# A change to a kernel

A Trainium2 kernel in raw Bass. Each change is traced through the code before it is run; then its result is given, and at the end why.

## The inputs

From the reference program:

~~~python
D_MODEL = 1024
BATCH = 1
SEQ = 512
DEPTH = 2
NORM_EPS = 1e-6
N_BUCKETS = 32
MAX_DISTANCE = 128
N_ATTN_HEADS = 8
SSM_HEADS = 8
SSM_HEAD_DIM = 64
SSM_D_INNER = SSM_HEADS * SSM_HEAD_DIM
SSM_GROUPS = 2
SSM_STATE = 128
SSM_CONV = 4
SSM_CHUNK = 128
SSM_CONV_CH = SSM_D_INNER + 2 * SSM_GROUPS * SSM_STATE
DSA_HEADS = N_ATTN_HEADS
DSA_HEAD_DIM = 64
IDX_HEADS = 4
IDX_DIM = 64
DSA_TOPK = 256
DSA_Q_BLOCK = 128
EVEN_SPLITS = (SSM_D_INNER, SSM_CONV_CH, SSM_HEADS, DSA_HEADS * DSA_HEAD_DIM, DSA_HEAD_DIM, DSA_HEAD_DIM, IDX_HEADS * IDX_DIM, IDX_DIM, IDX_HEADS)
EVEN_COLS = sum(EVEN_SPLITS)
EVEN_MIX = SSM_D_INNER + DSA_HEADS * DSA_HEAD_DIM
NSA_HEADS = N_ATTN_HEADS
NSA_KV_GROUPS = 2
NSA_HEAD_DIM = 128
NSA_KV_DIM = NSA_KV_GROUPS * NSA_HEAD_DIM
CMP_BLOCK = 32
CMP_STRIDE = 16
SEL_BLOCK = 64
SEL_TOPN = 16
WINDOW = 512
NSA_Q_BLOCK = 32
ODD_SPLITS = (NSA_HEADS * NSA_HEAD_DIM,) + (NSA_KV_DIM,) * 6 + (3 * NSA_HEADS,)
ODD_COLS = sum(ODD_SPLITS)
~~~

The reference program's inputs, by name, type and shape:

~~~text
x: float32 [1, 512, 1024]
rel_bias: float32 [32, 8]
attn_norm: float32 [2, 1024]
ffn_norm: float32 [2, 1024]
even_w_in: float32 [1, 1024, 2508]
even_conv_w: float32 [1, 4, 1024]
even_conv_b: float32 [1, 1024]
even_dt_bias: float32 [1, 8]
even_a_log: float32 [1, 8]
even_d_skip: float32 [1, 8]
even_ssm_norm: float32 [1, 512]
even_q_norm: float32 [1, 64]
even_k_norm: float32 [1, 64]
even_w_out: float32 [1, 1024, 1024]
odd_w_in: float32 [1, 1024, 2584]
odd_q_norm: float32 [1, 128]
odd_kc_norm: float32 [1, 128]
odd_ks_norm: float32 [1, 128]
odd_kw_norm: float32 [1, 128]
odd_cmp_pos_k: float32 [1, 32, 128]
odd_cmp_pos_v: float32 [1, 32, 128]
odd_cmp_k_w1: float32 [1, 4096, 128]
odd_cmp_k_w2: float32 [1, 128, 128]
odd_cmp_v_w1: float32 [1, 4096, 128]
odd_cmp_v_w2: float32 [1, 128, 128]
odd_w_out: float32 [1, 1024, 1024]
moe_router_group: float32 [2, 1024, 4]
moe_router_expert: float32 [2, 4, 1024, 8]
moe_w_gate: float32 [2, 32, 1024, 512]
moe_w_up: float32 [2, 32, 1024, 512]
moe_w_down: float32 [2, 32, 512, 1024]
~~~

## The kernel

This version passes the check below. Parts that the changes do not touch are left out, as marked.

~~~python
from contextlib import ExitStack, contextmanager
import numpy as np
import concourse.bass as bass
from concourse import mybir
F32 = mybir.dt.float32
BF16 = mybir.dt.bfloat16
I32 = mybir.dt.int32
ALU = mybir.AluOpType
ACT = mybir.ActivationFunctionType
AX = mybir.AxisListType
P = 128
SEQ, DM = 512, 1024
NT = SEQ // P
KD = DM // P
EPS = 1e-6
NEG = -1e30
CLAMP = 1e20
TAKEN = -3e38
NB, HEADS = 32, 8
BIAS_W = 2 * SEQ
TW = SEQ + P * (NT - 1)
SH, SD, SN, SG = 8, 64, 128, 2
# ... lines 23 to 40 left out
OG, OD = 2, 128
# ... lines 42 to 49 left out
MG, EPG = 4, 8
NE = MG * EPG
FF = 512
NA = 2 * SEQ
CAP = 64
AWAY = 1000
NX = (NA - 1) // (CAP + 1)
NBLK = NE + NX
ROWS = NBLK * CAP
NR = MG + NE
FH = FF // 2
EW = 2 * KD * FF + (FF // P) * DM
RING = 3
TRIPS = NE // RING
MORE = SEQ // CAP - 1
O_RING = 0
O_X = RING * EW
O_HT = O_X + NT * DM
O_ROWS = O_HT + KD * SEQ
# ... lines 69 to 85 left out
class Chain:
    def __init__(self, eng, sem):
        self.eng, self.sem, self.n, self.term = eng, sem, 0, None
# ... lines 89 to 95 left out
    def loose(self, ins):
        self.n += 1
        ins.then_inc(self.sem, 1)
# ... lines 99 to 117 left out
def past(name):
    return COUNTS_ON[name][1] if name in COUNTS_ON else 0
# ... lines 120 to 122 left out
    def sb(self, name, shape, dt=F32):
        return self.ctx.enter_context(self.nc.sbuf_tensor(name, shape, dt))
# ... lines 125 to 129 left out
def bcast_rows(ap, n, parts=P):
    return bass.AP(ap.tensor, ap.offset, [[0, parts], [1, n]])
def split(ap, *dims):
    names = "abcd"[:len(dims)]
    return ap.rearrange(f"p ({' '.join(names)}) -> p {' '.join(names)}", **dict(zip(names, dims)))
def build(nc, ins, out):
    ctx = ExitStack()
    with ctx:
        ctx.enter_context(nc.allow_non_contiguous_dma(reason="small parameters, channels onto partitions"))
        env = Env(nc, ctx)
        sb, S = env.sb, env.s
        dram = lambda name, shape: nc.dram_tensor(name, shape, F32, kind="Internal").ap()
        arena = sb("arena", [P, ARENA])
        bank = [ctx.enter_context(nc.psum_tensor(f"bank{n}", [P, 512], F32)) for n in range(8)]
        def at(off, *dims):
            n = int(np.prod(dims))
            return split(arena[:, off:off + n], *dims) if len(dims) > 1 else arena[:, off:off + n]
        bias_row_d = dram("bias_row_d", [HEADS, BIAS_W])
        y_d = [dram(f"y_d{n}", [2 * NA, 512]) for n in range(2)]
        ident = sb("ident", [P, P])
# ... lines 150 to 154 left out
        score_base = sb("score_base", [P, SEQ])
        minus1 = sb("minus1", [P, 3])
        nhalf = sb("nhalf", [P, 36])
# ... lines 158 to 164 left out
        gain = sb("gain", [P, DM])
        ss = sb("ss", [P, NT])
        rstd = sb("rstd", [P, NT])
        def half_of(ap):
            return ap.bitcast(BF16)
        HB = DM // 2
# ... lines 171 to 186 stand in the diff
            for i in range(NT):
                x_ready(act, i)
                nc.scalar.activation(rows[:, i, :], xt[:, i, :], ACT.Square,
# ... lines 190 to 201 stand in the diff
            nc.vector.scalar_tensor_tensor(rows[:, i, :], xt[:, i, :], rstd[:, i:i + 1], gain[:], ALU.mult,
                                           ALU.mult).then_inc(S("norm_row"), 1)
# ... lines 204 to 206 left out
        def turn_pe(pe, tag, src, ready, then=None):
            for i in range(NT + 1):
# ... lines 209 to 213 left out
                for half in range(2):
                    if i >= 2:
                        pe.wait_ge(S(f"turn_out{half}"), NT * TURN[tag] + i - 1)
# ... lines 217 to 219 left out
                    mm.then_inc(S("turned"), 1)
                if then and i >= 1:
                    then(i - 1)
        def turn_evac(eng, tag, dst, i, half):
            eng.wait_ge(S("turned"), 2 * NT * TURN[tag] + 2 * i + half + 1)
            d = dst[:, 4 * half:4 * half + 4, i * P:(i + 1) * P]
            b = split(bank[(2 * i + half) % 4][:, :], 4, P)
            ins_ = nc.vector.tensor_copy(d, b) if half else nc.scalar.activation(d, b, ACT.Copy)
            ins_.then_inc(S(f"turn_out{half}"), 1)
        def turned(eng, tag):
            eng.wait_ge(S("turn_out0"), NT * (TURN[tag] + 1))
            eng.wait_ge(S("turn_out1"), NT * (TURN[tag] + 1))
        TILE_PAIRS = ((0, NT - 1), tuple(range(1, NT - 1)))
        TILES = [i for pair in TILE_PAIRS for i in pair]
        score_bank = [bank[0], bank[1], bank[6], bank[7]]
        class Attention:
# ... lines 236 to 290 left out
            def turn(self, pe, u):
                if u["n"] - 2 in self.by_n:
                    self.copied(pe, self.by_n[u["n"] - 2])
                b = bank[2 + u["n"] % 2]
                if "m" in u:
                    pe.wait_ge(self.sem("ex"), u["a"] + 1)
                    for kt, w in self.tiles(u):
                        mm = nc.tensor.transpose(b[0:w, kt * P:(kt + 1) * P],
                                                 self.p[:, u["a"] % 4, kt * P:kt * P + w], ident[:])
                else:
                    self.finished(pe, u["needs"])
                    if u["ready"]:
                        pe.wait_ge(*u["ready"])
                    for k in range(4):
                        mm = nc.tensor.transpose(b[:, k * P:(k + 1) * P], u["src"][:, k * P:(k + 1) * P], ident[:])
                mm.then_inc(self.sem("tr"), 1)
# ... lines 307 to 328 left out
            def copy_out(self, eng, u):
                eng.wait_ge(self.sem("tr"), u["n"] + 1)
                b = bank[2 + u["n"] % 2]
                if "m" in u:
                    if u["a"] - 2 >= self.base["a"]:
                        eng.wait_ge(self.sem("pv"), u["a"] - 1)
                    w, nk = min(P, u["L"]), len(self.tiles(u))
                    d, s_ = self.pT[0:w, u["a"] % 2, 0:nk, :], split(b[0:w, 0:nk * P], nk, P)
                else:
                    d, s_ = u["dst"], split(b[:, :], 4, P)
                ins_ = nc.scalar.activation(d, s_, ACT.Copy) if u["copy"] == "act" else nc.vector.tensor_copy(d, s_)
                ins_.then_inc(self.sem(f"copied_{u['copy']}"), 1)
            def act(self, act):
                for t in range(len(self.all) + 2):
                    if t >= 2 and self.all[t - 2]["copy"] == "act":
                        self.copy_out(act, self.all[t - 2])
                    if t < len(self.seq) and "m" in self.seq[t]:
# ... lines 346 to 350 left out
                        nc.scalar.activation(p, p, ACT.Exp, bias=self.negm[:, u["a"] % 4:u["a"] % 4 + 1], scale=-1.0,
                                             accum_out=self.sums[:, u["m"] % 4, u["b"]:u["b"] + 1]).then_inc(self.sem("ex"), 1)
            def dve(self, dve, link):
                N = len(self.seq)
                for t in range(N + 5):
                    if t < N and "m" in self.seq[t]:
# ... lines 357 to 361 left out
                        ins_ = nc.vector.tensor_tensor_reduce(
                            out=self.p[:, u["a"] % 4, 0:L], in0=score_bank[u["a"] % 4][:, 0:L], in1=u["bias"],
                            scale=-1.0, scalar=3e38, op0=ALU.add, op1=ALU.min, accum_out=negm)
                        if u.get("clamp"):
                            link(ins_)
                            ins_ = nc.vector.tensor_scalar(negm, negm, CLAMP, None, ALU.min)
                        ins_.then_inc(self.sem("lg"), 1)
# ... lines 369 to 378 left out
            def pool(self, pool):
                for u in self.seq:
                    if u.get("b") == self.NB - 1:
# ... lines 382 to 392 stand in the diff
            nt = f"m{L}n"
            att.scored(pe, att.after["a"] - 1)
            def project(half, i):
# ... lines 396 to 400 left out
                if n >= 4:
                    pe.wait_ge(S(f"{tag}_add"), past(f"{tag}_add") + n - 3)
                for k in range(KD):
# ... lines 404 to 464 stand in the diff
            for half in range(2):
                for i in range(NT):
                    n = half * NT + i
                    dve.wait_ge(S(f"{tag}_mm"), past(f"{tag}_mm") + n + 1)
# ... lines 469 to 504 stand in the diff
        xtok = at(e0, NT, DI)
        btok = at(e0 + NT * DI, NT, SG * SN)
# ... lines 507 to 542 left out
        relb = sb("relb", [NB + 1, HEADS])
        conv_w = sb("conv_w", [P, TAPS, CT])
        conv_b = sb("conv_b", [P, CT])
# ... lines 546 to 554 stand in the diff
        EV_CHUNKS = [[(C_IQ, EVEN_COLS - C_IQ)], [(C_XBC, 512)], [(C_XBC + 512, 512)], [(C_Z, DI)], [(C_Q, HEADS * HD)]]
        W_TOK = IH * ID + ID
# ... lines 557 to 568 left out
        def even_sp(sp):
            for i in range(NT):
                sp.dma_start(xt[:, i, :], ins["x"][0, i * P:(i + 1) * P, :]).then_inc(S("x_in"), 16)
            sp.dma_start(gain[:], bcast_rows(ins["attn_norm"][0, :], DM)).then_inc(S("gain_in"), 16)
# ... lines 573 to 577 left out
            sp.dma_start(relb[0:NB, :], ins["rel_bias"]).then_inc(S("table_in"), 16)
            sp.dma_start(table[0:NB + 1, :], ins["bucket_table"]).then_inc(S("table_in"), 16)
            load_chunk(sp, 1, EV_CHUNKS, w_in, ew, "ep", CHUNK_JOBS)
            sp.dma_start(conv_b[:], ins["even_conv_b"][0].rearrange("(c p) -> p c", p=P)).then_inc(S("par_in"), 16)
# ... lines 582 to 879 left out
        def even_pool(pool):
# ... lines 881 to 914 left out
            for c in range(CT):
                pool.wait_ge(S("taps"), TAPS * (c + 1))
                for k in range(1, TAPS):
                    ins_ = g_.tensor_tensor(xbcS[:, c, :], xbcS[:, c, :], tap[c % 2][:, k - 1, :], ALU.add)
# ... lines 919 to 939 left out
        def even_dve(dve, link):
# ... lines 941 to 974 left out
            v_.tensor_tensor(to_end[:], alast[:], acum[:], ALU.subtract).then_inc(S("acum"), 1)
# ... lines 976 to 991 left out
            def ssm_row(i):
                dve.wait_ge(S("y_rstd"), i + 1)
                for g in range(SG):
                    cs = slice(g * 256, (g + 1) * 256)
                    ins_ = v_.scalar_tensor_tensor(rows_m[:, 0, i, cs], y_t[:, cs], ssg[:, g:g + 1], ssm_gain[:, cs],
# ... lines 997 to 1059 left out
        def mix_turn(tile, half, src, dst, needs, copy, ready=None):
# ... lines 1061 to 1097 left out
        assert o0 <= O_OW and 6 * SEQ <= 2 * OG * CB * NC
        ow = [at(O_OW + n * KD * 512, KD, 512) for n in range(3)]
# ... lines 1100 to 1106 stand in the diff
        qk_gain = sb("qk_gain", [P, 4])
        posT = sb("posT", [P, 2, CB])
# ... lines 1109 to 1115 left out
        def odd_sp(sp):
            sp.wait_ge(S("m_x"), 2 * NT)
            for n, name in enumerate(("odd_cmp_k_w1", "odd_cmp_v_w1")):
                sp.dma_start(cw1[n], ins[name][0].rearrange("(r d) h -> d r h", d=OD)).then_inc(S(f"cw1_in{n}"), 16)
            for n, name in enumerate(("odd_q_norm", "odd_ks_norm", "odd_kw_norm", "odd_kc_norm")):
                sp.dma_start(qk_gain[:, n:n + 1], ins[name][0].rearrange("(p c) -> p c", c=1)).then_inc(S("opar_in"), 16)
            for n, name in enumerate(("odd_cmp_pos_k", "odd_cmp_pos_v")):
                sp.dma_start(posT[:, n, :], ins[name][0].rearrange("r d -> d r")).then_inc(S("opar_in"), 16)
            for n, name in enumerate(("odd_cmp_k_w2", "odd_cmp_v_w2")):
                sp.dma_start(cw2[:, n, :], ins[name][0]).then_inc(S("opar_in"), 16)
# ... lines 1126 to 1130 left out
            sp.dma_start(o_wo[1], ins["odd_w_out"][0, :, 512:1024].rearrange("(k p) c -> p k c", p=P)).then_inc(S("oo_w1"), 16)
# ... lines 1132 to 1282 left out
        def odd_dve(dve, link):
            v_ = nc.vector
            norm_turns(dve, "n2")
            for i in range(NT):
                dve.wait_ge(S("op_ev"), past("op_ev") + K_K + i + 1)
                for q in range(2):
                    k_ = krows[:, q, i, :]
                    link(v_.tensor_tensor(ojunk, k_, k_, ALU.mult))
                    ins_ = v_.tensor_reduce(oss[:, i, HEADS + 2 * q:HEADS + 2 * q + 2], split(ojunk, OG, OD), AX.X, ALU.add)
# ... lines 1292 to 1339 left out
        def odd_weigh(a, pool, u):
# ... lines 1341 to 1343 left out
            nc.gpsimd.tensor_tensor(c_, c_, minus1[:], ALU.pow).then_inc(S("recip"), 1)
# ... lines 1345 to 1364 left out
        odd_att = Attention("oa", O_ORDER, odd_branches,
                            {**{18 + n: [odd_turn(TILES[n // 2], n % 2)] for n in range(4)},
                             26: [odd_turn(TILES[2], 0)], 27: [odd_turn(TILES[3], 0)],
# ... lines 1368 to 1390 stand in the diff
        oh_g = at(r0, NT, MG); r0 += NT * MG
        es = at(r0, NT, EPG); r0 += NT * EPG
        oh_e = at(r0, 2, NT, EPG); r0 += 2 * NT * EPG
# ... lines 1394 to 1425 stand in the diff
        def down_weights(sp, t, layer, e, u):
            src = ins["moe_w_down"][layer, bass.ds(e, 1)].rearrange("e (h p j) d -> p (e h) (j d)", h=2, j=2)
            sp.dma_start(wd[u].rearrange("p (h j) d -> p h (j d)", h=2), src).then_inc(S(f"{t}_wd{u}"), 16)
        def weights(sp, t, layer, e, u):
            for h in range(2):
                half_weights(sp, t, layer, e, u, h)
            down_weights(sp, t, layer, e, u)
# ... lines 1433 to 1445 stand in the diff
        def turn_rows():
            for j in range(4):
                mm = nc.tensor.transpose(bank[0][:, j * P:(j + 1) * P], xe[:, j::4], ident[:])
# ... lines 1449 to 1482 left out
        def ones_for(dve, t, c, e):
            dve.wait_ge(S(f"{t}_picked"), c + 1)
            pick_ones(e).then_inc(S(f"{t}_ones"), 1)
# ... lines 1486 to 1491 left out
        def picked(pe, t, c):
            pick_begin(pe, t, c)
            pick_end(pe, t, c)
# ... lines 1495 to 1512 left out
        def down(pe, t, c, cu, u):
# ... lines 1514 to 1535 left out
        def per_expert(eng, L, body, first=None):
# ... lines 1537 to 1549 left out
        def fence(eng, t, L):
            eng.wait_ge(S(f"{t}_yfree"), NE * (L + 1) + RING)
        def further(eng, t, layer, body, first=None, last=None, none=None):
            eng.wait_ge(S("m_routed"), past("m_routed") + layer + 1)
# ... lines 1554 to 1572 left out
            eng.nop()
        def moe_sp(sp, L, mixed, prev_norm, att):
# ... lines 1575 to 1580 stand in the diff
                             ins["moe_router_expert"][L, g].rearrange("(k p) e -> p k e", p=P)).then_inc(S(f"{t}_rw"), 16)
            att.done(sp)
# ... lines 1583 to 1591 stand in the diff
                sp.wait_ge(S(f"{t}_gu"), c + 1 + L * NE)
# ... lines 1593 to 1599 stand in the diff
                next_weights(u, u)
            with sp.Fori(1, TRIPS - 1) as it:
                for u in range(RING):
# ... lines 1603 to 1607 left out
            def body(j):
                sp.wait_ge(S(f"{x}_step"), j * X_STEPS + 1)
                e = sp.value_load(more_i[0:1, bass.ds(j + 1, 1)], min_val=0, max_val=NE - 1)
# ... lines 1611 to 1617 stand in the diff
            pe.sem_inc(S(f"{x}_step"), 1)
            if L == 0:
                pe.sem_inc(S(f"{t}_dn"), 1)
                pe.sem_inc(S(f"{t}_hturn"), 1)
                pe.sem_inc(S(f"{t}_xturn"), 1)
                pe.sem_inc(S(f"{t}_picked"), 1)
            pe.wait_ge(S(f"{t}_oh"), past("m_oh") + L + 1)
            for i in range(NT):
                for j in range(i + 1):
                    mm = nc.tensor.matmul(bank[5][:, i * NE:(i + 1) * NE], (tri_strict if j == i else onesb)[:], oh_sum[:, j, :],
                                          start=(j == 0), stop=(j == i))
# ... lines 1629 to 1638 stand in the diff
                for n in range(2 * NT):
                    mm = nc.tensor.matmul(bank[5][:, 0:NE], flat(is_slot[:, n]), named[:, n, :],
                                          start=(n == 0), stop=(n == 2 * NT - 1))
                mm.then_inc(S(f"{t}_slots"), 1)
            def body(e, c, cu, u, after):
# ... lines 1644 to 1649 left out
                if after >= 2:
                    pick_begin(pe, t, c + 2)
# ... lines 1652 to 1657 stand in the diff
                x_step(pe, x, j, X_ONES)
                pick_rows()
# ... lines 1660 to 1676 left out
        def moe_act(act, L):
            t, x = "m", f"mx{L}"
            if L == 0:
                act.sem_inc(S(f"{t}_xT"), 1)
# ... lines 1681 to 1692 stand in the diff
                    rows_out(act, t, c + 1)
                if after >= 1:
# ... lines 1695 to 1700 stand in the diff
                x_step(act, x, j, X_SLOTS)
                copy_picked().then_inc(S(f"{x}_step"), 1)
# ... lines 1703 to 1707 left out
                nc.scalar.activation(yb[:, 0, :], bank[3][:, :], ACT.Copy).then_inc(S(f"{x}_step"), 1)
            further(act, t, L, more, last=lambda n: wait_apart(act, (S(f"{x}_step"), n * X_STEPS + 1)),
                    none=lambda: fence(act, t, L))
            for i in range(NT):
# ... lines 1712 to 1718 stand in the diff
                scatter_y(t, L, e % RING, e)
                pool.wait_ge(S(f"{t}_yout"), 16 * (L * NE + e + 1))
                pool.sem_inc(S(f"{t}_yfree"), 1)
            def more(j):
                x_step(pool, x, j, X_COPIED)
                pool.sem_inc(S(f"{x}_copied"), 1)
                scatter_y(x, L, 0, NE)
                pool.wait_ge(S(f"{x}_yout"), 16 * (j + 1))
                pool.sem_inc(S(f"{x}_step"), 1)
            further(pool, t, L, more)
        def moe_dve(dve, L, link):
            t, x = "m", f"mx{L}"
            v_ = nc.vector
# ... lines 1732 to 1739 stand in the diff
            def first_max(vals, n, mx, onehot):
                link(v_.tensor_reduce(mx.unsqueeze(2), vals, AX.X, ALU.max))
                link(v_.tensor_tensor(eqs[:, :, 0:n], vals, bc(mx, n), ALU.is_equal))
                link(v_.scalar_tensor_tensor(cand[:, :, 0:n], eqs[:, :, 0:n], -100.0,
                                             iota32[:, 0:n].unsqueeze(1).broadcast_to((P, NT, n)), ALU.mult, ALU.add))
# ... lines 1745 to 1777 stand in the diff
            link(v_.tensor_reduce(xn.unsqueeze(2), cmp_, AX.X, ALU.add))
# ... lines 1779 to 1784 stand in the diff
                    split(prod.rearrange("p a b -> p (a b)"), 2, NT, NE)[:, k], oh[:, k], place, ALU.mult))
            link(v_.tensor_reduce(pos.unsqueeze(2), prod, AX.X, ALU.add))
# ... lines 1787 to 1796 left out
            for r in range(2):
                ins_ = v_.tensor_tensor(is_slot[:, :, r, :], pos.unsqueeze(2).broadcast_to((P, 2 * NT, CAP)),
# ... lines 1799 to 1804 stand in the diff
            link(v_.tensor_tensor(cmpx, xend.unsqueeze(1).broadcast_to((P, NX, NE)), iota32[:, 0:NX].unsqueeze(2).broadcast_to((P, NX, NE)), ALU.is_le))
            link(v_.tensor_reduce(more_f[:, 1:].unsqueeze(2), cmpx, AX.X, ALU.add))
            link(v_.tensor_copy(more_f[:, 0:1], xend[:, NE - 1:NE]))
            link(v_.tensor_scalar(more_i[:], more_f, float(NE - 1), None, ALU.min))
            dve.sem_inc(S(f"{t}_routed"), 1)
# ... lines 1810 to 1816 left out
            def more(j):
# ... lines 1818 to 1824 left out
                v_.tensor_tensor(pick, x_slot[:, 0:NT, 0, :], x_slot[:, NT:, 0, :], ALU.add).then_inc(S(f"{x}_step"), 1)
# ... lines 1826 to 1899 left out
~~~

## The check

Each version is built for the chip and then run in the instruction-level simulator with its race detector on. The run must end, and the outputs must be finite and agree with the reference within bounds. A version can fail by a data race, a semaphore race, a deadlock, NaN or inf, wrong values, a read of memory that it has not written, or a refusal by the build. The simulator fills memory that was never written with NaN and refuses most reads of bytes that still belong to an earlier tile.

## Change 1, to the kernel above

~~~diff
--- before.py
+++ after.py
@@ -171,16 +171,17 @@
         spare = [at(O_HT + n * HB, HB) for n in range(8)]
         parts = [[half_of(spare[n]) for n in range(4)],
                  [half_of(spare[4 + n]) for n in range(4)],
-                 [half_of(score_base[:]), half_of(at(O_ROWS, HB)), half_of(gain[:, 0:HB]), half_of(gain[:, HB:DM])]]
+                 [half_of(score_base[:]), half_of(at(O_ROWS, HB)), half_of(at(O_ROWS + HB, HB)), half_of(gain[:, HB:DM])]]
         mT = at(2 * EW + 2 * KD * FF, KD, SEQ)
-        O_ROUTE = 2 * EW + KD * FF
-        rT = at(O_ROUTE, SEQ)
+        O_ROUTE = 3 * EW - DM
+        gcol = sb("gcol", [P, KD])
+        ss1 = sb("ss1", [P, NT])
         router_w = [sb(f"router_w{n}", [P, KD, NR]) for n in range(2)]
         xt = at(O_X, NT, DM)
         hT = at(O_HT, KD, SEQ)
         rows = at(O_ROWS, NT, DM)
         NORM = {"n0": 0, "m0n": 1, "n2": 2, "m1n": 3}
-        TURN = {"n0": 0, "m0n": 1, "n2": 2, "m1n": 3}
+        TURN = {"n0": 0, "n2": 1}
         def rows_ready(eng, tag, tiles):
             eng.wait_ge(S("norm_row"), NT * NORM[tag] + tiles)
         def norm_act(act, tag, x_ready):
@@ -190,12 +191,28 @@
                                      accum_out=ss[:, i:i + 1]).then_inc(S("norm_sq"), 1)
         def norm_pool(pool, tag):
             for i in range(NT):
-                n = NT * NORM[tag] + i + 1
+                n = NT * TURN[tag] + i + 1
                 pool.wait_ge(S("norm_sq"), n)
                 s_ = ss[:, i:i + 1]
                 nc.gpsimd.tensor_scalar(s_, s_, 1.0 / DM, EPS, ALU.mult, ALU.add).then_inc(S("norm_ms"), 1)
                 pool.wait_ge(S("norm_ms"), n)
                 nc.gpsimd.tensor_tensor(rstd[:, i:i + 1], s_, nhalf[:, 0:1], ALU.pow).then_inc(S("norm_rstd"), 1)
+        def mix_pool(pool, L):
+            pool.wait_ge(S("m_rw"), past("m_rw") + 16 * 6 * (L + 1))
+            nc.gpsimd.tensor_tensor(router_w[L][:], router_w[L][:], gcol[:].unsqueeze(2).broadcast_to((P, KD, NR)),
+                                    ALU.mult).then_inc(S("m_rws"), 1)
+            for i in range(NT):
+                pool.wait_ge(S("mix_sq"), NT * (2 * L + 1) + i + 1)
+                s_, n = ss[:, i:i + 1], 2 * (NT * L + i)
+                nc.gpsimd.tensor_tensor(s_, s_, ss1[:, i:i + 1], ALU.add).then_inc(S("mix_ms"), 1)
+                pool.wait_ge(S("mix_ms"), n + 1)
+                nc.gpsimd.tensor_scalar(s_, s_, 1.0 / DM, EPS, ALU.mult, ALU.add).then_inc(S("mix_ms"), 1)
+                pool.wait_ge(S("mix_ms"), n + 2)
+                nc.gpsimd.tensor_tensor(rstd[:, i:i + 1], s_, nhalf[:, 0:1], ALU.pow).then_inc(S("norm_rstd"), 1)
+                if i == 1:
+                    low_part(pool, nc.gpsimd, L, 0)
+            low_part(pool, nc.gpsimd, L, 1)
+            low_part(pool, nc.gpsimd, L, 2)
         def norm_row(dve, tag, i):
             dve.wait_ge(S("norm_rstd"), NT * NORM[tag] + i + 1)
             dve.wait_ge(S("gain_in"), 16 * (NORM[tag] + 1))
@@ -382,11 +399,15 @@
                         pool.wait_ge(self.sem("ex"), u["a"] + 1)
                         self.finished(pool, u["m"] - 4)
                         self.weigh(self, pool, u).then_inc(self.sem("coef"), 1)
-        def route_out(i, n):
-            b, c = (bank[5], 0) if i == NT - 1 else (bank[3], i * P)
-            return b[0:NR, c:c + n * P]
-        def mix_turn_bank(i, half):
-            return bank[(2 * i + half) % 3]
+        MIX_TURNS = [(i, half) for half in range(2) for i in range(NT)]
+        MIX_LAST = 2 * NT - 1
+        def mix_turn_bank(n, k=0):
+            return bank[(n + (n == MIX_LAST and k >= 2)) % 3]
+        def mix_turned(eng, L, n):
+            if n % 2 == 0 or n == MIX_LAST:
+                eng.wait_ge(S("mix_out0"), (NT + 1) * L + (n + 1) // 2 + 1)
+            if n % 2:
+                eng.wait_ge(S("mix_out1"), NT * L + n // 2 + 1)
         def mix_bank(n):
             return bank[4 + (n + 2) % 4]
         def outproj_pe(pe, att, tag, mixT, wo, L):
@@ -404,61 +425,72 @@
                     mm = nc.tensor.matmul(mix_bank(n)[:, :], mixT[:, k, i * P:(i + 1) * P], wo[half][:, k, :],
                                           start=(k == 0), stop=(k == KD - 1))
                 mm.then_inc(S(f"{tag}_mm"), 1)
-            def turn(i):
-                rows_ready(pe, nt, i + 1)
-                for half in range(2):
-                    if 2 * i + half >= 3:
-                        pe.wait_ge(S(f"turn_out{1 - half}"), NT * TURN[nt] + (2 * i + half - 3) // 2 + 1)
-                    for k in range(4):
-                        mm = nc.tensor.transpose(mix_turn_bank(i, half)[:, k * P:(k + 1) * P],
-                                                 rows[:, i, (4 * half + k) * P:(4 * half + k + 1) * P], ident[:])
-                    mm.then_inc(S("turned"), 1)
-            def route(i):
-                if i == 0:
-                    pe.wait_ge(S("m_rw"), past("m_rw") + 16 * 5 * (L + 1))
-                for half in range(2):
-                    pe.wait_ge(S(f"turn_out{half}"), NT * TURN[nt] + i + 1)
-                for k in range(KD):
-                    mm = nc.tensor.matmul(route_out(i, 1), router_w[L][:, k, :], mT[:, k, i * P:(i + 1) * P],
-                                          start=(k == 0), stop=(k == KD - 1))
-                if i >= NT - 2:
+            def turn(n):
+                i, half = MIX_TURNS[n]
+                pe.wait_ge(S(f"{tag}_add"), past(f"{tag}_add") + (NT + i if half else TILES.index(i)) + 1)
+                if n >= 3:
+                    mix_turned(pe, L, n - 3)
+                if n == MIX_LAST:
+                    mix_turned(pe, L, n - 2)
+                for k in range(4):
+                    mm = nc.tensor.transpose(mix_turn_bank(n, k)[:, k * P:(k + 1) * P],
+                                             xt[:, i, (4 * half + k) * P:(4 * half + k + 1) * P], ident[:])
+                    if k == 3 or (n == MIX_LAST and k == 1):
+                        mm.then_inc(S("mix_turned"), 1)
+            def route(n):
+                i, half = MIX_TURNS[n]
+                if n == 0:
+                    pe.wait_ge(S("m_rws"), L + 1)
+                mix_turned(pe, L, n)
+                for k in range(4 * half, 4 * half + 4):
+                    mm = nc.tensor.matmul(bank[3][:, i * NR:(i + 1) * NR], mT[:, k, i * P:(i + 1) * P], router_w[L][:, k, :],
+                                          start=(n == 0 and k == 0), stop=(n == MIX_LAST and k == KD - 1))
+                if n == MIX_LAST:
                     mm.then_inc(S("m_rmm"), 1)
             project(0, TILES[0])
             att.tail_turns(pe)
             for i in TILES[1:]:
                 project(0, i)
             project(1, 0)
+            turn(0)
+            turn(1)
             project(1, 1)
-            turn(0)
+            turn(2)
+            turn(3)
+            turn(4)
+            route(0)
+            route(1)
             project(1, 2)
-            turn(1)
-            route(0)
+            route(2)
+            route(3)
+            turn(5)
+            route(4)
+            turn(6)
+            route(5)
             project(1, 3)
-            turn(2)
-            route(1)
-            route(2)
-            turn(3)
-            route(3)
-            pe.wait_ge(S("m_rT"), 2 * (L + 1))
-            for i in range(NT):
-                mm = nc.tensor.transpose(bank[4][:, i * NR:(i + 1) * NR], rT[0:NR, i * P:(i + 1) * P], ident[0:NR, 0:NR])
-            mm.then_inc(S("m_lgt"), 1)
+            route(6)
+            turn(7)
+            route(7)
         def outproj_act(act, tag, L):
             nt = f"m{L}n"
-            for i in range(NT):
-                act.wait_ge(S(f"{tag}_add"), past(f"{tag}_add") + NT + i + 1)
-                nc.scalar.activation(rows[:, i, :], xt[:, i, :], ACT.Square,
-                                     accum_out=ss[:, i:i + 1]).then_inc(S("norm_sq"), 1)
-                if i >= 1:
-                    mix_turn_out(act, nt, i - 1, 0)
+            def squares(half, i, n):
+                act.wait_ge(S(f"{tag}_add"), past(f"{tag}_add") + n + 1)
+                cs = slice(half * 512, (half + 1) * 512)
+                nc.scalar.activation(rows[:, i, cs], xt[:, i, cs], ACT.Square,
+                                     accum_out=(ss, ss1)[half][:, i:i + 1]).then_inc(S("mix_sq"), 1)
+            def high_part(i):
                 rows_ready(act, nt, i + 1)
                 nc.scalar.activation(parts[0][i], rows[:, i, :], ACT.Copy).then_inc(S("m_hi"), 1)
+            for n, i in enumerate(TILES):
+                squares(0, i, n)
+            for i in range(NT):
+                squares(1, i, NT + i)
+                mix_turn_out(act, True, L, 2 * i if i < NT - 1 else MIX_LAST)
                 if i >= 1:
                     middle_part(act, L, i - 1)
-            mix_turn_out(act, nt, NT - 1, 0)
-            for n, cols in enumerate((slice(0, 3 * P), slice(3 * P, 4 * P))):
-                act.wait_ge(S("m_rmm"), past("m_rmm") + 2 * L + n + 1)
-                nc.scalar.activation(rT[0:NR, cols], route_out(3 * n, 3 - 2 * n), ACT.Copy).then_inc(S("m_rT"), 1)
+                high_part(i)
+                if i == NT - 2:
+                    mix_turn_out(act, True, L, 2 * (NT - 1))
             middle_part(act, L, NT - 1)
         def outproj_dve(dve, tag, L):
             nt = f"m{L}n"
@@ -469,36 +501,32 @@
                     xs = xt[:, i if half else TILES[i], half * 512:(half + 1) * 512]
                     nc.vector.tensor_tensor(xs, xs, mix_bank(n)[:, :], ALU.add).then_inc(S(f"{tag}_add"), 1)
                     if half == 1:
-                        if i >= 1:
-                            mix_turn_out(dve, nt, i - 1, 1)
-                        norm_row(dve, nt, i)
+                        mix_turn_out(dve, False, L, 2 * i + 1)
                         if i >= 1:
                             rest_part(dve, L, i - 1)
-                        if i == NT - 2:
-                            low_part(dve, L, 0)
-                            low_part(dve, L, 1)
-            mix_turn_out(dve, nt, NT - 1, 1)
-            low_part(dve, L, 2)
-            rest_part(dve, L, NT - 1)
-        def mix_turn_out(eng, nt, i, half):
-            eng.wait_ge(S("turned"), 2 * NT * TURN[nt] + 2 * i + half + 1)
-            d = mT[:, 4 * half:4 * half + 4, i * P:(i + 1) * P]
-            b = split(mix_turn_bank(i, half)[:, :], 4, P)
-            ins_ = nc.vector.tensor_copy(d, b) if half else nc.scalar.activation(d, b, ACT.Copy)
-            ins_.then_inc(S(f"turn_out{half}"), 1)
+                        if i < NT - 1:
+                            norm_row(dve, nt, i)
+        def mix_turn_out(eng, act, L, n):
+            eng.wait_ge(S("mix_turned"), (2 * NT + 1) * L + n + 1 + (n == MIX_LAST and not act))
+            i, half = MIX_TURNS[n]
+            ks = (slice(0, 2) if act else slice(2, 4)) if n == MIX_LAST else slice(0, 4)
+            d = mT[:, 4 * half + ks.start:4 * half + ks.stop, i * P:(i + 1) * P]
+            b = split(mix_turn_bank(n, ks.start)[:, :], 4, P)[:, ks, :]
+            ins_ = nc.scalar.activation(d, b, ACT.Copy) if act else nc.vector.tensor_copy(d, b)
+            ins_.then_inc(S("mix_out0" if act else "mix_out1"), 1)
         def rest_part(dve, L, i):
             dve.wait_ge(S("m_hi"), NT * L + i + 1)
             nc.vector.tensor_tensor(rows[:, i, :], rows[:, i, :], parts[0][i], ALU.subtract).then_inc(S("m_rest"), 1)
         def middle_part(act, L, i):
             act.wait_ge(S("m_rest"), NT * L + i + 1)
             nc.scalar.activation(parts[1][i], rows[:, i, :], ACT.Copy).then_inc(S("m_mid"), 1)
-        def low_part(dve, L, i):
-            dve.wait_ge(S("m_mid"), NT * L + i + 1)
-            if i == 1:
-                dve.wait_ge(S("m_lo"), NT * L + 1)
-            if i >= 2:
-                dve.wait_ge(S("norm_row"), NT * (NORM[f"m{L}n"] + 1))
-            nc.vector.tensor_tensor(parts[2][i], rows[:, i, :], parts[1][i], ALU.subtract).then_inc(S("m_lo"), 1)
+        def low_part(eng, e_, L, i):
+            eng.wait_ge(S("m_mid"), NT * L + i + 1)
+            if i in (1, 2):
+                eng.wait_ge(S("m_lo"), NT * L + 1)
+            if i == NT - 1:
+                eng.wait_ge(S("norm_row"), NT * (NORM[f"m{L}n"] + 1))
+            e_.tensor_tensor(parts[2][i], rows[:, i, :], parts[1][i], ALU.subtract).then_inc(S("m_lo"), 1)
         e0 = O_RING
         T = at(e0, HEADS, TW); e0 += HEADS * TW
         xbcT = at(e0, CT, SEQ + TAPS - 1)
@@ -546,9 +574,8 @@
         dt_bias = sb("dt_bias", [P, SH]); a_log = sb("a_log", [P, SH]); d_skip = sb("d_skip", [P, SH])
         head_gain = sb("head_gain", [P, 2])
         m8 = sb("m8", [P, 8])
-        dt = sb("dt", [P, NT, SH]); dt_e = sb("dt_e", [P, NT, SH]); dA = sb("dA", [P, NT, SH])
-        acum = sb("acum", [P, NT, SH]); eac = sb("eac", [P, NT, SH])
-        alast = sb("alast", [P, NT, SH]); cdecay = sb("cdecay", [P, NT, SH]); to_end = sb("to_end", [P, NT, SH])
+        per_step = sb("per_step", [P, 8 * NT * SH])
+        dt, dt_e, dA, acum, eac, alast, cdecay, to_end = (split(per_step[:, n * NT * SH:(n + 1) * NT * SH], NT, SH) for n in range(8))
         ssq = sb("ssq", [P, NT, HEADS + 1])
         ssg = sb("ssg", [P, 2])
         w_in = ins["even_w_in"][0]
@@ -1100,7 +1127,7 @@
         cw1 = [at(0, CB, OD), at(HEADS * TW, CB, OD)]
         o_wo = [hT, ow[0]]
         o_mixT = at(O_OW + KD * 512, KD, SEQ)
-        gl = sb("gl", [P, NT, 3, HEADS])
+        gl = split(per_step[:, 0:NT * 3 * HEADS], NT, 3, HEADS)
         gT = rows[:, NT - 1, 512:DM]
         gates = sb("gates", [P, NT, HEADS, 3])
         oss = sb("oss", [P, NT, HEADS + 4])
@@ -1368,23 +1395,25 @@
                              "tail": [odd_turn(i, 1) for i in TILES[2:]]},
                             o_work, odd_weigh, odd_finish, before=even_att)
         weight = sb("weight", [P, 2, NT])
+        r_rows = sb("r_rows", [P, 5 * NE])
         more_i = sb("more_i", [P, 1 + NX], I32)
         dest_f = sb("dest_f", [P, 2 * NT])
         blk_rows = sb("blk_rows", [P, CAP])
-        m0 = O_ROWS + HB
+        m0 = O_ROWS + 2 * HB
         pick = split(half_of(at(m0, NT * CAP // 2)), NT, CAP); m0 += NT * CAP // 2
-        xe = at(m0, 512); m0 += 512
+        place = at(m0, NT, NE); m0 += NT * NE
+        xe = gain[:, 0:512]
         xeT = at(m0, 4, P); m0 += 512
         hidT = at(m0, 2, P); m0 += 256
         act_g = at(m0, FH); m0 += FH
         hid = at(m0, FH); m0 += FH
+        O_YB = m0
         yb = at(m0, RING, 512); m0 += RING * 512
-        place = at(m0, NT, NE); m0 += NT * NE
         assert m0 <= O_ROWS + NT * DM
         y_rows = at(O_HT, 2, NT, DM)
         wgu = [at(u * EW, 2, KD, FF) for u in range(RING)]
         wd = [at(u * EW + 2 * KD * FF, FF // P, DM) for u in range(RING)]
-        r0 = O_ROUTE + SEQ
+        r0 = O_ROUTE
         lgt = at(r0, NT, NR); r0 += NT * NR
         cand = at(r0, NT, EPG); r0 += NT * EPG
         eqs = at(r0, NT, EPG); r0 += NT * EPG
@@ -1394,32 +1423,26 @@
         prod = at(r0, 2 * NT, NE); r0 += 2 * NT * NE
         oh = at(r0, 2, NT, NE); r0 += 2 * NT * NE
         oh_sum = split(arena[:, r0:r0 + NT * NE // 2].bitcast(BF16), NT, NE); r0 += NT * NE // 2
-        load = at(r0, NE); r0 += NE
-        xn = at(r0, NE); r0 += NE
-        xend = at(r0, NE); r0 += NE
-        xrow = at(r0, NE); r0 += NE
-        cmp_ = at(r0, NE, MORE); r0 += NE * MORE
-        cmpx = at(r0, NX, NE); r0 += NX * NE
         more_f = at(r0, 1 + NX); r0 += 1 + NX
         small = at(r0, 12, NT); r0 += 12 * NT
         pos = at(r0, 2 * NT); r0 += 2 * NT
         base = at(r0, 2 * NT); r0 += 2 * NT
         xbase = at(r0, 2 * NT); r0 += 2 * NT
         over = at(r0, 2 * NT); r0 += 2 * NT
-        onesr = at(r0, NE); r0 += NE
-        is_slot = at(r0, 2 * NT, 2, CAP); r0 += 2 * NT * P
+        assert r0 <= O_ROUTE + DM
+        load, xn, xend, xrow, onesr = (split(r_rows[:], 5, NE)[:, n] for n in range(5))
+        row_f, no_row = prod[:, 0], prod[:, 1]
+        r0 = O_YB
+        is_slot = at(r0, 2 * NT, 2, CAP)
+        cmpx = at(r0, NX, NE); r0 += 2 * NT * P
         named = at(r0, 2 * NT, NE); r0 += 2 * NT * NE
-        row_f = at(r0, NE); r0 += NE
-        no_row = at(r0, NE); r0 += NE
+        cmp_ = at(r0, NE, MORE); r0 += NE * MORE
+        assert r0 <= O_YB + RING * 512
         x_slot = at(EW, 2 * NT, 2, CAP)
         x_row_f, x_no_row = at(EW + 1024, 1), at(EW + 1025, 1)
-        assert r0 <= O_ROUTE + KD * FF
         def one_half(sp, t, layer, e, u, n, h):
             src = ins[("moe_w_gate", "moe_w_up")[n]][layer, bass.ds(e, 1), h * 512:(h + 1) * 512].rearrange("e (p j) f -> p e (j f)", j=4)
             sp.dma_start(wgu[u][:, n, 4 * h:4 * h + 4].rearrange("p (e j) f -> p e (j f)", e=1), src).then_inc(S(f"{t}_{('wgu', 'wgv')[h]}{u}"), 16)
-        def one_weight(sp, t, layer, e, u, n):
-            for h in range(2):
-                one_half(sp, t, layer, e, u, n, h)
         def half_weights(sp, t, layer, e, u, h):
             for n in range(2):
                 one_half(sp, t, layer, e, u, n, h)
@@ -1433,13 +1456,15 @@
         def pick_ones(e):
             return nc.vector.tensor_tensor(pick, place[:, :, bass.ds(e, 1)].broadcast_to((P, NT, CAP)),
                                            slots[:].unsqueeze(1).broadcast_to((P, NT, CAP)), ALU.is_equal)
+        def pick_tile(part, i):
+            for h in range(2):
+                mm = nc.tensor.matmul(bank[4][h * CAP:(h + 1) * CAP, :], pick[:, i, :], parts[part][i][:, h * 512:(h + 1) * 512],
+                                      start=(part == 0 and i == 0), stop=(part == 2 and i == NT - 1))
+            return mm
         def pick_rows(passes=range(3)):
             for part in passes:
                 for i in range(NT):
-                    for h in range(2):
-                        mm = nc.tensor.matmul(bank[4][h * CAP:(h + 1) * CAP, :], pick[:, i, :],
-                                              parts[part][i][:, h * 512:(h + 1) * 512],
-                                              start=(part == 0 and i == 0), stop=(part == 2 and i == NT - 1))
+                    mm = pick_tile(part, i)
             return mm
         def copy_picked():
             return nc.scalar.activation(xe, bank[4][:, :], ACT.Copy)
@@ -1575,6 +1600,9 @@
             t, x = "m", f"mx{L}"
             rows_ready(sp, prev_norm, NT)
             sp.dma_start(gain[:], bcast_rows(ins["ffn_norm"][L, :], DM)).then_inc(S("gain_in"), 16)
+            if L:
+                sp.wait_ge(S("m_rws"), L)
+            sp.dma_start(gcol[:], ins["ffn_norm"][L].rearrange("(k p) -> p k", p=P)).then_inc(S(f"{t}_rw"), 16)
             sp.dma_start(router_w[L][:, :, 0:MG], ins["moe_router_group"][L].rearrange("(k p) g -> p k g", p=P)).then_inc(S(f"{t}_rw"), 16)
             for g in range(MG):
                 sp.dma_start(router_w[L][:, :, MG + g * EPG:MG + (g + 1) * EPG],
@@ -1583,9 +1611,12 @@
             for u in range(2):
                 weights(sp, t, L, u, u)
             sp.wait_ge(S(f"{mixed}_add"), past(f"{mixed}_add") + 2 * NT)
-            one_weight(sp, t, L, 2, 2, 0)
-            sp.wait_ge(S("m_rmm"), past("m_rmm") + 2 * (L + 1))
-            down_weights(sp, t, L, 2, 2)
+            for h in range(2):
+                half_weights(sp, t, L, 2, 2, h)
+            sp.wait_ge(S("m_rmm"), past("m_rmm") + L + 1)
+            down = ins["moe_w_down"][L, 2].rearrange("(h p j) d -> h p j d", h=2, j=2)
+            sp.dma_start(wd[2][:, 0:2, :], down[0]).then_inc(S(f"{t}_wd2"), 16)
+            sp.dma_start(wd[2][:, 2, :], down[1][:, 0]).then_inc(S("m_wdq"), 16)
             def next_weights(c, u):
                 sp.wait_ge(S(f"{t}_guh"), c + 1 + L * NE)
                 half_weights(sp, t, L, c + RING, u, 0)
@@ -1593,7 +1624,7 @@
                 half_weights(sp, t, L, c + RING, u, 1)
                 if u == 0 and isinstance(c, int) and c == 0:
                     sp.wait_ge(S(f"{t}_routed"), past("m_routed") + L + 1)
-                    one_weight(sp, t, L, 2, 2, 1)
+                    sp.dma_start(wd[2][:, 3, :], down[1][:, 1]).then_inc(S("m_wdq"), 16)
                 sp.wait_ge(S(f"{t}_dn"), c + 2 + L * NE)
                 down_weights(sp, t, L, c + RING, u)
             for u in range(RING):
@@ -1611,7 +1642,7 @@
                 weights(sp, x, L, e, 0)
             further(sp, t, L, body, last=lambda n: wait_apart(sp, (S(f"{x}_step"), n * X_STEPS + 1)))
             if L == 0:
-                sp.wait_ge(S(f"{t}_picked"), NE + 1)
+                sp.wait_ge(S(f"{t}_xturn"), NE + 1)
                 sp.dma_start(gain[:], bcast_rows(ins["attn_norm"][1, :], DM)).then_inc(S("gain_in"), 16)
         def moe_pe(pe, L):
             t, x = "m", f"mx{L}"
@@ -1629,10 +1660,13 @@
             for j in range(NT):
                 mm = nc.tensor.matmul(bank[6][:, 0:NE], onesb[:], oh_sum[:, j, :], start=(j == 0), stop=(j == NT - 1))
             mm.then_inc(S(f"{t}_cnt"), 1)
-            pe.wait_ge(S(f"{t}_hi"), NT * (L + 1))
-            pe.wait_ge(S(f"{t}_mid"), NT * (L + 1))
-            pe.wait_ge(S(f"{t}_lo"), NT * (L + 1))
-            picked(pe, t, L * NE)
+            pe.wait_ge(S(f"{t}_ones"), L * NE + 1)
+            pe.wait_ge(S(f"{t}_rows"), L * NE + 1)
+            for part, made in enumerate(("m_hi", "m_mid", "m_lo")):
+                for i in range(NT):
+                    pe.wait_ge(S(made), NT * L + (i + 1 if part < 2 else max(i + 1, NT - 1)))
+                    mm = pick_tile(part, i)
+            mm.then_inc(S(f"{t}_picked"), 1)
             x_turn(pe, t, L * NE)
             def slot_names():
                 pe.wait_ge(S(f"{t}_named"), L + 1)
@@ -1652,6 +1686,8 @@
                 hid_turn(pe, t, c)
                 if after >= 2:
                     pick_end(pe, t, c + 2)
+                if isinstance(c, int) and c == L * NE + 2:
+                    pe.wait_ge(S("m_wdq"), 32 * (L + 1))
                 down(pe, t, c, cu, u)
             per_expert(pe, L, body)
             def more(j):
@@ -1681,12 +1717,11 @@
                 act.sem_inc(S(f"{t}_y"), 1)
                 act.sem_inc(S(f"{t}_rows"), 1)
                 act.sem_inc(S(f"{t}_yfree"), RING)
-            act.wait_ge(S(f"{t}_d"), 2 * L + 1)
-            nc.scalar.activation(small[:, 0:4, :], small[:, 0:4, :], ACT.Exp).then_inc(S(f"{t}_exp"), 1)
-            act.wait_ge(S(f"{t}_d"), 2 * L + 2)
-            nc.scalar.activation(small[:, 8, :], small[:, 8, :], ACT.Exp).then_inc(S(f"{t}_exp"), 1)
             rows_out(act, t, L * NE)
             x_out(act, t, L * NE)
+            act.wait_ge(S(f"{t}_d"), L + 1)
+            nc.scalar.activation(small[:, 0:4, :], small[:, 0:4, :], ACT.Exp)
+            nc.scalar.activation(small[:, 8, :], small[:, 8, :], ACT.Exp).then_inc(S(f"{t}_exp"), 1)
             def body(e, c, cu, u, after):
                 silu(act, t, c)
                 if isinstance(c, int) and c == L * NE:
@@ -1695,6 +1730,8 @@
                     x_out(act, t, c + 1)
                 if after >= 2:
                     rows_out(act, t, c + 2)
+                if isinstance(c, int) and c == L * NE:
+                    act.wait_ge(S(f"{t}_routed"), past("m_routed") + L + 1)
                 y_out(act, t, c, u)
             per_expert(act, L, body)
             def more(j):
@@ -1712,7 +1749,7 @@
                 act.dma_start(y_rows[:, :, i, :], y_d[L].rearrange("(t k h) c -> t k (h c)", k=2, h=2)[i * P:(i + 1) * P]).then_inc(S(f"{t}_yin{i}"), 16)
         def moe_pool(pool, L):
             t, x = "m", f"mx{L}"
-            norm_pool(pool, f"m{L}n")
+            mix_pool(pool, L)
             pool.wait_ge(S(f"{t}_slot_rows"), L + 1)
             for e in range(NE):
                 pool.wait_ge(S(f"{t}_y"), L * NE + e + 2)
@@ -1732,8 +1769,9 @@
             if L == 0:
                 dve.sem_inc(S(f"{t}_hid"), 1)
                 dve.sem_inc(S(f"{t}_hT"), 1)
-            dve.wait_ge(S("m_lgt"), L + 1)
-            link(v_.tensor_copy(lgt, split(bank[4][:, 0:NT * NR], NT, NR)))
+            dve.wait_ge(S("norm_rstd"), NT * (NORM[f"m{L}n"] + 1))
+            dve.wait_ge(S("m_rmm"), past("m_rmm") + L + 1)
+            link(v_.tensor_tensor(lgt, split(bank[3][:, 0:NT * NR], NT, NR), rstd[:].unsqueeze(2).broadcast_to((P, NT, NR)), ALU.mult))
             gl_, el_ = lgt[:, :, 0:MG], lgt[:, :, MG:].rearrange("p i (g e) -> p i g e", g=MG)
             def bc(ap, n):
                 return ap.unsqueeze(2).broadcast_to((P, NT, n))
@@ -1745,33 +1783,30 @@
                 link(v_.tensor_reduce(small[:, 11, :].unsqueeze(2), cand[:, :, 0:n], AX.X, ALU.min))
                 link(v_.tensor_tensor(onehot, cand[:, :, 0:n], bc(small[:, 11, :], n), ALU.is_equal))
             first_max(gl_, MG, small[:, 4, :], oh_g)
-            v_.tensor_tensor(small[:, 0:4, :].rearrange("p g i -> p i g"), gl_, bc(small[:, 4, :], MG), ALU.subtract).then_inc(S(f"{t}_d"), 1)
             pg = prod[:, 0:NT, :].rearrange("p i (e g) -> p i e g", g=MG)
             link(v_.tensor_tensor(pg, el_.rearrange("p i g e -> p i e g"), oh_g.unsqueeze(2).broadcast_to((P, NT, EPG, MG)), ALU.mult))
             link(v_.tensor_reduce(es.unsqueeze(3), pg, AX.X, ALU.add))
             first_max(es, EPG, small[:, 5, :], oh_e[:, 0])
             link(v_.scalar_tensor_tensor(es, oh_e[:, 0], NEG, es, ALU.mult, ALU.add))
             first_max(es, EPG, small[:, 6, :], oh_e[:, 1])
-            v_.tensor_tensor(small[:, 8, :], small[:, 6, :], small[:, 5, :], ALU.subtract).then_inc(S(f"{t}_d"), 1)
-            for k in range(2):
-                ins_ = v_.tensor_tensor(oh[:, k].rearrange("p i (g e) -> p i g e", g=MG), oh_g.unsqueeze(3).broadcast_to((P, NT, MG, EPG)),
-                                        oh_e[:, k].unsqueeze(2).broadcast_to((P, NT, MG, EPG)), ALU.mult)
-                link(ins_)
-            v_.tensor_tensor(oh_sum, oh[:, 0], oh[:, 1], ALU.add).then_inc(S(f"{t}_oh"), 1)
-            low_part(dve, L, NT - 1)
+            by_expert = lambda ap: ap.unsqueeze(2).broadcast_to((P, NT, MG, EPG))
+            by_group = oh_g.unsqueeze(3).broadcast_to((P, NT, MG, EPG))
+            link(v_.tensor_tensor(es, oh_e[:, 0], oh_e[:, 1], ALU.add))
+            v_.tensor_tensor(oh_sum.rearrange("p i (g e) -> p i g e", g=MG), by_group, by_expert(es), ALU.mult).then_inc(S(f"{t}_oh"), 1)
+            norm_row(dve, f"m{L}n", NT - 1)
             dve.wait_ge(S(f"{t}_oh"), past("m_oh") + L + 1)
-            dve.wait_ge(S("m_lo"), NT * (L + 1))
+            dve.wait_ge(S("m_lo"), NT * L + 2)
             dve.wait_ge(S(f"{t}_cnt"), past("m_cnt") + L + 1)
             link(v_.scalar_tensor_tensor(place, oh_sum, -float(AWAY), split(bank[5][:, 0:NT * NE], NT, NE), ALU.mult, ALU.add))
-            for e in range(2):
-                ones_for(dve, t, L * NE + e, e)
-            dve.wait_ge(S(f"{t}_exp"), 2 * L + 1)
-            link(v_.tensor_reduce(small[:, 7, :].unsqueeze(2), small[:, 0:4, :].rearrange("p g i -> p i g"), AX.X, ALU.add))
-            dve.wait_ge(S(f"{t}_exp"), 2 * L + 2)
-            link(v_.tensor_scalar(small[:, 9, :], small[:, 8, :], 1.0, None, ALU.add))
-            link(v_.tensor_tensor(small[:, 9, :], small[:, 9, :], small[:, 7, :], ALU.mult))
-            link(v_.reciprocal(weight[:, 0, :], small[:, 9, :]))
-            link(v_.tensor_tensor(weight[:, 1, :], weight[:, 0, :], small[:, 8, :], ALU.mult))
+            ones_for(dve, t, L * NE, 0)
+            rest_part(dve, L, NT - 1)
+            link.loose(v_.tensor_tensor(small[:, 0:4, :].rearrange("p g i -> p i g"), gl_, bc(small[:, 4, :], MG), ALU.subtract))
+            link(v_.tensor_tensor(small[:, 8, :], small[:, 6, :], small[:, 5, :], ALU.subtract))
+            dve.sem_inc(S(f"{t}_d"), 1)
+            for k in range(2):
+                link.loose(v_.tensor_tensor(oh[:, k].rearrange("p i (g e) -> p i g e", g=MG), by_group, by_expert(oh_e[:, k]), ALU.mult))
+            low_part(dve, nc.vector, L, NT - 1)
+            dve.wait_ge(S("m_lo"), NT * (L + 1))
             link.loose(v_.memset(onesr, 1.0))
             link(v_.tensor_copy(load, bank[6][:, 0:NE]))
             link(v_.tensor_tensor(cmp_, load.unsqueeze(2).broadcast_to((P, NE, MORE)), more_at[:].unsqueeze(1).broadcast_to((P, NE, MORE)), ALU.is_gt))
@@ -1779,6 +1814,7 @@
             link(v_.tensor_tensor_scan(xend, onesr, xn, 0.0, ALU.mult, ALU.add))
             link(v_.tensor_tensor(xrow, xend, xn, ALU.subtract))
             link(v_.tensor_scalar(xrow, xrow, float(CAP), float(CAP * NE - CAP + AWAY), ALU.mult, ALU.add))
+            ones_for(dve, t, L * NE + 1, 1)
             ohf = oh.rearrange("p k i e -> p (k i) e")
             for k in range(2):
                 (link if k else link.loose)(v_.tensor_tensor(
@@ -1799,6 +1835,12 @@
                                         slots[:].unsqueeze(1).broadcast_to((P, 2 * NT, CAP)), ALU.is_equal)
                 if r:
                     ins_.then_inc(S(f"{t}_named"), 1)
+            dve.wait_ge(S(f"{t}_exp"), L + 1)
+            link(v_.tensor_reduce(small[:, 7, :].unsqueeze(2), small[:, 0:4, :].rearrange("p g i -> p i g"), AX.X, ALU.add))
+            link(v_.tensor_scalar(small[:, 9, :], small[:, 8, :], 1.0, None, ALU.add))
+            link(v_.tensor_tensor(small[:, 9, :], small[:, 9, :], small[:, 7, :], ALU.mult))
+            link(v_.reciprocal(weight[:, 0, :], small[:, 9, :]))
+            link(v_.tensor_tensor(weight[:, 1, :], weight[:, 0, :], small[:, 8, :], ALU.mult))
             rows_of_slots(dve, link, slot_row[:, 0:NE], bank[5][:, 0:NE], row_f, no_row,
                           (S(f"{t}_slots"), L + 1)).then_inc(S(f"{t}_slot_rows"), 1)
             dve.wait_ge(S(f"{t}_slot_rows"), L + 1)
~~~

### Trace

**1. The hunks in order.**
- `parts[2][2]` moves to `O_ROWS+HB`; `O_ROUTE` becomes `3*EW - DM`; `gcol` and `ss1` are new; `TURN` shrinks to two tags.
- `norm_pool` counts by `TURN`. The new `mix_pool` scales `router_w`, makes `rstd` and runs low parts 0, 1, 2 on Pool.
- `mix_turn_bank`, `mix_turned` and the PE order change: raw `xt` is turned, and logits gather in bank 3.
- `outproj_act` and `outproj_dve` are reordered; `mix_turn_out` and `low_part` are rewritten (`mix_out0/1`, `m_lo`).
- `dt`…`to_end` and `gl` share `per_step`.
- Routing buffers move: `place`, `xe` (in `gain`), `is_slot`, `cmp_`, `cmpx` and `named` (over `yb`), `r_rows`.
- `moe_sp` loads `gcol` and splits `wd[2]` with `m_wdq`. `moe_pe` picks tile by tile. `moe_act` moves its Exps. `moe_dve` spreads low part 3, the one-hots and the weights.

**2. Norm counters.** `norm_sq` and `norm_ms` now come only from n0 and n2, so `NT * TURN[tag] + i + 1` gives 1..4 and 5..8. `norm_rstd` still rises in all four norms, and `norm_row` uses `NORM`. `mix_sq` rises 8 per layer. Pool waits for 5..8 in layer 0 and 13..16 in layer 1, each reached by `squares(1, i)`. `mix_ms` takes two per tile, n+1 then n+2. These agree.

**3. Router weights.** The DMAs on `m_rw` are `gcol`, the group weights and four expert ones: 6, matching `16 * 6 * (L + 1)`. The second `gcol` load waits for `m_rws` 1, after Pool's first read. PE waits for `m_rws` L+1 at `route(0)`.

**4. Turn banks.** Banks for n = 0..6 are 0,1,2,0,1,2,0. Turn 7 uses bank 1 for k = 0,1 and bank 2 for k = 2,3. Turn 3 waits for copy 0 and turn 6 for copy 3. Turn 7 waits for copy 4 (`mix_out0` 3) and copy 5 (`mix_out1` 3). ACT copies 0,2,4,6,7 raise `mix_out0` to 5; DVE copies 1,3,5,7 raise `mix_out1` to 4. `mix_turned(7)` wants 5 and 4. The `mix_turned` semaphore rises 9 per layer: ACT waits for 8 on the last turn and DVE for 9. While ACT reads bank 1, PE writes bank 2, so no bank is shared.

**5. Does the interleaving deadlock?** `route(4)` needs ACT copy 4, which follows `squares(1,2)` and hence add 7; project(1,2) precedes it on PE. `route(6)` needs ACT copy 6, after `high_part(2)`, hence `norm_row(2)`, hence Pool `rstd` 3. Pool first clears `low_part(0)`, which needs `m_mid` 1, from ACT in trip i=1. That needs `rest_part(0)`, issued by DVE in its trip i=1. Turn 7 needs add 8, from project(1,3). ACT then blocks in `high_part(3)` until `norm_row(3)`, issued after `m_oh`; that needs only `m_rmm` and `rstd`. No cycle appears.

**6. Bank 3 logits.** Only n=0, k=0 has `start`. It clears the bits of the whole bank over the written quadrants, as the Trainium skill's PSUM page states. Other columns then overwrite on first touch and add afterwards. DVE reads after `m_rmm`.

**7. Space and reuse.** The `O_ROUTE` sum is 144+32+32+16+32+64+256+256+64+16+48+32 = 992, at most 1024. Over `yb`: 1024+256+224 = 1504, at most 1536. `m0` starts at tile 1 of `rows` and ends at 1024+1536+1536 = 4096, exact. `gl` needs 96 of 256. ACT waits for `m_routed` before the first `y_out`, which protects `is_slot`. The `wd[2][:, 3]` load waits for it too, and PE waits for `m_wdq` 32(L+1), both loads. `xe` in `gain` is reloaded only after `m_xturn` NE+1.

**8. Earlier writes into `rows`.** `squares(0, ...)` now starts at add 1. Whether a tail source overlaps `rows[:, 0, 0:512]` depends on `rows_m` and the turn sources, which are left out; no verdict is drawn from it.

**9. Low parts over tile 0.** `parts[2][1]` and `parts[2][2]` cover both halves of `rows[:, 0]`. `if i in (1, 2): eng.wait_ge(S("m_lo"), NT * L + 1)` orders both after low part 0 has read that tile. `place` and `pick` lie in tile 1, and DVE waits for `m_lo` 2 first. Can that 2 include DVE's own increment? No: DVE's low part comes after that wait. Only Pool's in-order increments can give 1 or 2.

**10. Who gives `m_lo` its third count?** Pool runs `low_part(pool, nc.gpsimd, L, 2)`, waiting for `m_mid` 3 and `m_lo` 1. DVE runs `low_part(dve, nc.vector, L, NT - 1)`, waiting for `m_mid` 4 and all `norm_row`. Both end in `.then_inc(S("m_lo"), 1)`. PE waits with `NT * L + (i + 1 if part < 2 else max(i + 1, NT - 1))`: for part 2 in layer 0 that is 3,3,3,4.

At value 2, low parts 0 and 1 are complete. The next increment may be Pool's for tile 2 or DVE's for tile 3. If DVE's comes first, PE's wait for 3 passes and `pick_tile(2, 2)` reads `parts[2][2]` while Pool may still be writing it.

**11. Does some path order Pool's tile 2 before DVE's tile 3?** DVE's waits before its low part are `norm_rstd` 4 (raised before Pool's low part 1), `m_rmm`, `m_oh`, `m_lo` 2, `m_cnt`, `m_picked` 1, `m_hi` 4 and `m_mid` 4. ACT's `m_mid` 4 follows `m_rest` 4 from DVE; ACT waits for nothing Pool does after low part 1. PE's `m_ones` and `m_rows` conditions do not involve Pool. Neither does Pool wait for DVE. The engines run independently, so no edge joins the two increments. DVE's later wait for 4 is sound, since all four are needed, but it comes after its own increment and does not repair PE's wait for 3.

**12. Remaining places.** The Exps follow `m_d` L+1, raised after the linked subtractions; DVE reads after `m_exp` L+1. `ones_for(..., 1)` waits for `m_picked` 2, after PE's first pick, which needs `m_lo` 4, already given by then. `cmp_` over tile 3 of `rows` follows `m_lo` 4.

**13. Weighing.** Counts, banks, space and liveness mostly close. The open fault is PE's `m_lo` wait for 3, which unordered increments from Pool and DVE can meet in either layer. Values would likely be right in usual timing, since Pool's tile 2 can start much earlier. The missing order stands on every schedule, though, so the race detector should object to the semaphore before any wrong value shows. The same gap could be reported as a data race on `parts[2][2]`, ranked second. The forecast is a semaphore race.

Verdict before the run: it fails with a semaphore race (chance of passing: 14 in 100).

### Result

The version failed with a semaphore race.

~~~text
SemaphoreRace: DVE (I-7554) increments semaphore 196:m_lo from 3 to 4 and is not ordered after PE (I-1628)'s wait for it >= 3, which can be met by Pool (I-6079) (incremented it to 3) and also by this update: on hardware the wait may pass after either.
~~~

## Trying a fix

Steps 10 and 11 found this: DVE's increment from 3 to 4 is tile 3's, Pool's to 3 is tile 2's, and PE waits for 3. DVE must count Pool's three before its low part, which keeps PE's tile-by-tile picks.

~~~diff
--- before.py
+++ after.py
@@ -527,4 +527,5 @@
             if i == NT - 1:
                 eng.wait_ge(S("norm_row"), NT * (NORM[f"m{L}n"] + 1))
+                eng.wait_ge(S("m_lo"), NT * L + NT - 1)
             e_.tensor_tensor(parts[2][i], rows[:, i, :], parts[1][i], ALU.subtract).then_inc(S("m_lo"), 1)
         e0 = O_RING
~~~

DVE's increment now comes after all three of Pool's, so PE's wait for 3 or 7 can count only finished parts of tiles 0 to 2. Pool's third low part needs `m_mid` 3 and `m_lo` 1, neither of which depends on DVE's low part, so no cycle arises. No count or space total changes. What remains is a second fault behind the first, chiefly the early squares over `rows` in the odd layer. Chance of passing: 76 in 100.

The patched version passed the check.

The pass confirms the order on `m_lo` and shows no second fault in the check; nothing was run on a chip. The patch cures the fault. It gives up the overlap of DVE's tile 3 part with Pool's tile 2 part. "DVE must count Pool's three" is too strong: PE could instead wait for all four before its third-part picks. The forecast's remaining risk rested on left-out lines, a guess that the run did not bear out.

## Why change 1 failed

A wait for at least a count is safe from a further increment that is ordered after the wait or after the increments it counted; this rule comes from how the race detector treats such waits. DVE's increment from 3 to 4 was ordered after neither PE's wait for 3 nor Pool's increment to 3. Before the change all four low parts ran on DVE, and PE waited for `NT * (L + 1)` before any pick.

A chip could be harmed: PE could read `parts[2][2]` while Pool was still writing it. The Trainium skill's architecture overview says that engines run in parallel and synchronize only through semaphores.

The trace in hindsight. Step 10 found the fault and step 11 looked for a saving order.

Three statements in step 11 are false. "`norm_rstd` 4": the wait is `NT * (NORM[f"m{L}n"] + 1)`, which is 8 in layer 0 and 16 in layer 1. "Neither does Pool wait for DVE": Pool's part 2 waits for `m_mid` 3, which follows `m_rest` 3 from DVE, and `mix_sq` follows DVE's adds. "PE's `m_ones` and `m_rows` conditions do not involve Pool": `ones_for(dve, t, L * NE, 0)` follows DVE's wait for `m_lo` 2, which Pool raises. The list of DVE's waits also leaves out `gain_in` in `norm_row` and the low part's own wait for `norm_row`, which step 10 names. None of these edges orders Pool's part 2 against DVE's tile 3 part, so the conclusion stands.

Step 8 left its doubt open on omitted lines. The patched version leaves those lines alone and passed, so the check did not object there. Step 13's second-ranked outcome, a data race on `parts[2][2]`, is the same gap, and the patched version closes it.

To carry over. When part of a series of increments moves to another engine, check every intermediate wait on that semaphore: an increment that the wait does not count is safe if it is ordered after the wait or after the increments that it counts. Otherwise, where the increments are equal, as here, a value short of the total does not say which producer has finished.
